# A change to a kernel

A Trainium2 kernel in raw Bass. Each change is traced through the code before it is run; then its result is given, and at the end why.

## The inputs

From the reference program:

~~~python
D_MODEL = 1024
BATCH = 1
SEQ = 128
DEPTH = 1
DEC_BATCH = 1
DEC_SEQ = 512
PAST_LEN = 128
GRID_W = 64
CONV_W = 512
CONV_K = 3
RET_HEADS = 4
RET_DK = 128
RET_DV = 128
RET_W = RET_HEADS * RET_DV
MIX_W = CONV_W + RET_W
IN_COLS = 3 * CONV_W + 2 * RET_HEADS * RET_DK + 2 * RET_W
CHUNK = 128
N_GROUPS = 4
EXPERTS_PER_GROUP = 8
N_EXPERTS = N_GROUPS * EXPERTS_PER_GROUP
TOP_K_INNER = 2
D_EXPERT = 256
ROPE_BASE = 10000.0
EPS = 1e-6
kernel_name = "hybrid_conv_retention_hmoe_diffusion_step"
_drawn_inputs = setup_inputs
def setup_inputs(seed: int = 0) -> dict:
    key = jax.random.key(seed)
    ks = jax.random.split(key, 24)
    f32 = jnp.float32
    nrm = lambda k, shape, s: jax.random.normal(k, shape, f32) * s
    base_decay = jnp.linspace(math.log(1.0 / 32.0), math.log(1.0 / 512.0), RET_HEADS, dtype=f32)
    st_shape = (DEC_BATCH, DEPTH, RET_HEADS, RET_DK, RET_DV)
    return {
        "x_prompt": nrm(ks[0], (BATCH, SEQ, D_MODEL), 1.0),
        "x_sample": nrm(ks[1], (DEC_BATCH, DEC_SEQ, D_MODEL), 1.0),
        "state_ret_fwd": nrm(ks[2], st_shape, 0.5),
        "state_ret_bwd": nrm(ks[3], st_shape, 0.5),
        "c": nrm(ks[4], (DEC_BATCH, D_MODEL), 1.0),
        "c_ctx": nrm(ks[5], (D_MODEL,), 1.0),
        "norm_mix_g": 1.0 + nrm(ks[6], (DEPTH, D_MODEL), 0.02),
        "norm_ffn_g": 1.0 + nrm(ks[7], (DEPTH, D_MODEL), 0.02),
        "w_ada": nrm(ks[8], (DEPTH, D_MODEL, 6 * D_MODEL), 0.5 * D_MODEL ** -0.5),
        "b_ada": nrm(ks[9], (DEPTH, 6 * D_MODEL), 0.02),
        "w_in": nrm(ks[10], (DEPTH, D_MODEL, IN_COLS), D_MODEL ** -0.5),
        "conv_w": nrm(ks[11], (DEPTH, CONV_K, CONV_W), CONV_K ** -0.5),
        "ret_decay_fwd": base_decay[None, :] + nrm(ks[12], (DEPTH, RET_HEADS), 0.01),
        "ret_decay_bwd": base_decay[None, :] + nrm(ks[13], (DEPTH, RET_HEADS), 0.01),
        "w_out": nrm(ks[14], (DEPTH, MIX_W, D_MODEL), MIX_W ** -0.5),
        "w_router_group": nrm(ks[15], (DEPTH, D_MODEL, N_GROUPS), D_MODEL ** -0.5),
        "b_router_group": nrm(ks[16], (DEPTH, N_GROUPS), 0.01),
        "w_router_expert": nrm(ks[17], (DEPTH, D_MODEL, N_EXPERTS), D_MODEL ** -0.5),
        "b_router_expert": nrm(ks[18], (DEPTH, N_EXPERTS), 0.01),
        "w_gate_e": nrm(ks[19], (DEPTH, N_EXPERTS, D_MODEL, D_EXPERT), D_MODEL ** -0.5),
        "w_up_e": nrm(ks[20], (DEPTH, N_EXPERTS, D_MODEL, D_EXPERT), D_MODEL ** -0.5),
        "w_down_e": nrm(ks[21], (DEPTH, N_EXPERTS, D_EXPERT, D_MODEL), D_EXPERT ** -0.5),
        "final_norm_g": 1.0 + nrm(ks[22], (D_MODEL,), 0.02),
    }
def setup_inputs(seed=0):
    import zlib
    import numpy as np
    out = dict(_drawn_inputs(seed))
    spreads = {}
    factors = {'state_ret_fwd': 3.157,
     'state_ret_bwd': 3.066,
     'norm_ffn_g': 4.75,
     'b_router_group': 8.0,
     'b_router_expert': 8.0,
     'final_norm_g': 2.825}
    for name, (base, spread) in spreads.items():
        noise = np.random.default_rng([zlib.crc32(name.encode()), seed]).standard_normal(out[name].shape)
        drawn = base * np.exp(spread * noise) if base else spread * noise
        out[name] = __import__('jax').numpy.asarray(drawn.astype(out[name].dtype))
    for name, factor in factors.items():
        out[name] = (out[name] * factor).astype(out[name].dtype)
    return out
~~~

## The kernel

This version passes the check below. Parts that the changes do not touch are left out, as marked.

~~~python
from contextlib import ExitStack
import numpy as np
import concourse.bass as bass
from concourse import mybir
P = 128
D = 1024
KT = D // P
NT = 5
TOK = NT * P
LAT = TOK - P
GRID_W = 64
CB = 4
HEADS = 4
DH = 128
W = HEADS * DH
SL = 512
EXPERTS = 32
GROUPS = 4
PER_GROUP = 8
DE = 256
# ... lines 21 to 23 left out
PAIRS = EXPERTS // 2
EPS = 1e-6
RING = 4
NSLOT = 6
SLOT = KT * 2 * DE + 2 * D
# ... lines 29 to 31 left out
IN_ORDER = (1, 2, 0, 3, 4, 5, 6)
FIRST_EXPERT_ITEM = ADA_ALL + N_IN + 2
ADA_ORDER = (0, 2, 1, 3)
X_PARTS = (slice(0, 1), slice(1, 3), slice(3, 5))
# ... lines 36 to 41 stand in the diff
QUARTER = SL // 4
PIECE = KT * QUARTER
# ... lines 44 to 47 left out
HALF_TOK = TOK // 2
SLOTS = (3, None, 1, 2) + (0, 1, 2, 0, 1, 2, 0) + (1, 2, 0, 3, 1, 2, 0, 3) + (1, 2)
E_SLOTS = (1, 2, 0, 4, 3, 5)
# ... lines 51 to 61 left out
CONSTS = {}
def const_table():
    i = np.arange(P, dtype=np.float64)
    parts = {}
    parts["ident"] = np.eye(P)
# ... lines 67 to 69 left out
    rows = np.zeros((P, len(ROW_MODS), 2))
    rows[0:SUM_ROWS] = parts["sel_pair"][0:SUM_ROWS, None, :]
    for n in range(len(ROW_MODS)):
        rows[SUM_ROWS + n, n, :] = 1.0
# ... lines 74 to 112 left out
def layer(nc, a, y_prompt, y_sample, new_f, new_b):
    kept_w = a["c_kept"].shape[1]
    early_w = a["c_early"].shape[1]
    xn2_rows = nc.dram_tensor("expert_in_rows", (TOK, D), F32, kind="Internal").ap()
# ... lines 117 to 119 left out
    x1_rows = nc.dram_tensor("residual_rows", (TOK, D), F32, kind="Internal").ap()
    with ExitStack() as ctx:
        def sb(name, shape, dt=F32):
            return ctx.enter_context(nc.sbuf_tensor(name, shape, dt))
        def sem(name):
            return ctx.enter_context(nc.semaphore(name))
        bank = [ctx.enter_context(nc.psum_tensor(f"bank{b}", [P, SL], F32)) for b in range(8)]
# ... lines 127 to 155 left out
        stat = sb("stat", [P, 4, NT])
# ... lines 157 to 169 left out
        def k(name):
            lo, hi = CONSTS[name]
            return kept[:, lo:hi]
        ident = k("ident")
# ... lines 174 to 184 left out
        def e(name):
            lo, hi = CONSTS[name]
# ... lines 187 to 194 left out
        rows = [arena_b[:, 2 * D * c:2 * D * c + 2 * D].rearrange("p (s n) -> p s n", s=2) for c in range(4)]
# ... lines 196 to 198 left out
        xn2 = [arena_a[:, D * ((t + 3) % NT):D * ((t + 3) % NT) + D] for t in range(NT)]
# ... lines 200 to 206 left out
        def tagged(t, j):
            lo = 128 + EXPERTS * (2 * t + j)
# ... lines 209 to 211 left out
        xe = arena_c[:, 0:2048].rearrange("p (b n) -> p b n", b=2)
# ... lines 213 to 229 left out
        got = flat[:, 0:2 * NT * D].rearrange("p (t j n) -> p t j n", t=NT, j=2)
        outb = flat[:, 2 * NT * D:(2 * NT + 2) * D].rearrange("p (b n) -> p b n", b=2)
        sq7 = flat[:, (2 * NT + 2) * D:(2 * NT + 3) * D]
        g_fin = arena_b[:, 4352:4352 + D]
        ring_in = [sem(f"ring_in{s}") for s in range(NSLOT)]
        down_in = [sem(f"down_in{s}") for s in range(NSLOT)]
        ada_second_in, first_in, one_added, scale_sum = (sem(n) for n in ("ada_second_in", "first_in", "one_added", "scale_sum"))
        c_in, b_ada_in, kept_in, small_in = sem("c_in"), sem("b_ada_in"), sem("kept_in"), sem("small_in")
        x_in = [sem(f"x_in{n}") for n in range(3)]
        decay_in, g_mix_in = sem("decay_in"), sem("g_mix_in")
        state_in, gffn_in, gfin_in = sem("state_in"), sem("gffn_in"), sem("gfin_in")
        cs_zero, cs_ready = sem("cs_zero"), sem("cs_ready")
        mod_mm, mod_ev, modrow_mm, modcol_mm, modrow_ev, mod_out = (sem(n) for n in (
            "mod_mm", "mod_ev", "modrow_mm", "modcol_mm", "modrow_ev", "mod_out0"))
        mod_out = [mod_out] + [sem(f"mod_out{c}") for c in range(1, 4)]
        b_late_in = sem("b_late_in")
        rows_in = [sem(f"rows_in{c}") for c in range(4)]
        scale2_ready = sem("scale2_ready")
        col_ready = sem("col_ready")
        ssq_done, ms_done, root_done, rstd_done = (sem(n) for n in ("ssq_done", "ms_done", "root_done", "rstd_done"))
        diag_ready, xT_mm, xT_act, xT_dve, xn_act, xn_dve = (sem(n) for n in (
            "diag_ready", "xT_mm", "xT_act", "xT_dve", "xn_act", "xn_dve"))
        xn_hi_ready, xn_lo_ready, w_hi_ready, w_lo_ready, quarter_mm, x_again, low_mm = (sem(n) for n in (
            "xn_hi_ready", "xn_lo_ready", "w_hi_ready", "w_lo_ready", "quarter_mm", "x_again", "low_mm"))
        dec_e, dec_u, dec_ln, dec_lg, dec_act, dec_done = (sem(n) for n in (
            "dec_e", "dec_u", "dec_ln", "dec_lg", "dec_act", "dec_done"))
        proj_mm, conv_c_ev, conv_h_ev, conv_b_ev = (sem(n) for n in ("proj_mm", "conv_c_ev", "conv_h_ev", "conv_b_ev"))
        qkvg_ev, rope_done = sem("qkvg_ev"), sem("rope_done")
        kd_ready, st_mm, st_ready, new_out = sem("kd_ready"), sem("st_mm"), sem("st_ready"), sem("new_out")
        qkT_mm, kT_ev, qT_ev, sc_mm, sm_ready, o_mm = (sem(n) for n in (
            "qkT_mm", "kT_ev", "qT_ev", "sc_mm", "sm_ready", "o_mm"))
        osq_done, oms_done, oroot_done, yr_ready, yT_mm, yT_ev = (sem(n) for n in (
            "osq_done", "oms_done", "oroot_done", "yr_ready", "yT_mm", "yT_ev"))
# ... lines 263 to 270 stand in the diff
        xe_in = [sem("xe_in0"), sem("xe_in1")]
# ... lines 272 to 280 stand in the diff
        step = sem("dve_step")
        ada_v = a["w_ada"][0].rearrange("(p k) n -> p k n", k=KT)
# ... lines 283 to 293 left out
        def landed(eng, item):
# ... lines 295 to 297 left out
            eng.wait_ge(ring_in[slot_of(item)], 16 * SLOTS[:item + 1].count(SLOTS[item]))
        def wide(item):
            if SLOTS[item] is None:
                return ada_second
            return ring[:, slot_of(item), 0:KT * SL].rearrange("p (k n) -> p k n", k=KT)
        early_uses = [SLOTS.count(s) for s in range(NSLOT)]
        e_slot = E_SLOTS
# ... lines 305 to 330 left out
        def expert_slot(s):
            if s == RING + 1:
                return x_flat
            return ring[:, s, :] if s < RING else arena_ab[:, 0:SLOT]
# ... lines 335 to 347 stand in the diff
                return
            kind, s = items[before[-1]]
# ... lines 350 to 359 left out
        def _(sp):
# ... lines 361 to 367 left out
            sp.dma_start(modsum[SUM_ROWS:BIASED_ROWS, :],
                         a["b_ada"].rearrange("a (s n) -> (a s) n", n=SL)[ROW_MODS[0]:ROW_MODS[-1] + 1, :]).then_inc(b_ada_in, 16)
            def gate_up_weights(s, gate_src, up_src):
                sp.dma_start(w_gate(s), gate_src).then_inc(ring_in[s], 16)
                sp.dma_start(w_up(s), up_src).then_inc(ring_in[s], 16)
            def down_weights(s, down_src):
# ... lines 374 to 376 left out
                else:
                    whole = expert_slot(s)[:, 2 * KT * DE:SLOT].rearrange("p (h n) -> p h n", h=2)
                    sp.dma_start(whole, down_src).then_inc(down_in[s], 16)
            for n in (0, 1, ADA_FIRST, 2, 3):
                if n == ADA_FIRST:
                    lo = SL * IN_ORDER[0]
                    sp.dma_start(wide(n)[:, 0:HALF_K, :], win_v[:, 0:HALF_K, lo:lo + SL]).then_inc(first_in, 16)
                else:
                    lo = SL * ADA_ORDER[n]
                    sp.dma_start(wide(n), ada_v[:, :, lo:lo + SL]).then_inc(ada_second_in if n == 1 else ring_in[slot_of(n)], 16)
            lo = SL * IN_ORDER[0]
            sp.dma_start(wide(ADA_FIRST)[:, HALF_K:KT, :], win_v[:, HALF_K:KT, lo:lo + SL]).then_inc(ring_in[slot_of(ADA_FIRST)], 16)
            sp.dma_start(early, a["c_early"]).then_inc(decay_in, 16)
            for n, (kind, s) in enumerate(items):
# ... lines 391 to 393 left out
                if kind == "ada":
                    src = ada_v[:, :, SL * s:SL * s + SL]
                elif kind == "in":
                    src = win_v[:, :, SL * IN_ORDER[s]:SL * IN_ORDER[s] + SL]
                else:
                    src = wout_v[:, :, SL * s:SL * s + SL]
                sp.dma_start(wide(n), src).then_inc(ring_in[slot_of(n)], 16)
# ... lines 401 to 404 left out
            gv = a["w_gate_e"][0].rearrange("e (p k) n -> e p k n", k=KT)
            uv = a["w_up_e"][0].rearrange("e (p k) n -> e p k n", k=KT)
            dv = a["w_down_e"][0].rearrange("e (p h) n -> e p h n", h=2)
            def gate_up_of(n):
                gate_up_weights(e_slot[n % NSLOT], gv[n], uv[n])
            def down_of(n):
                down_weights(e_slot[n % NSLOT], dv[n])
            sp.wait_ge(o_mm, NT)
            sp.wait_ge(yT_mm, NT)
            sp.wait_ge(modrow_ev, len(ROW_MODS))
            for n in (0, 1, 2, 4):
# ... lines 416 to 443 stand in the diff
            gate_up_of(4)
            for n in range(NSLOT, EXPERTS):
                sp.wait_ge(gu_mm, n - NSLOT + 1)
                gate_up_of(n)
                sp.wait_ge(down_mm, n - NSLOT + 1)
                down_of(n)
            sp.wait_ge(gu_mm, EXPERTS - 2)
            kept_rows = x1_rows.rearrange("(t p) n -> p t n", p=P)
# ... lines 452 to 457 stand in the diff
                with sp.Fori(0, count) as m:
                    for j in range(2):
# ... lines 460 to 462 left out
                        gate_up_weights(e_slot[j], gv[ex].rearrange("e p k n -> (e p) k n"),
                                        uv[ex].rearrange("e p k n -> (e p) k n"))
                        down_weights(e_slot[j], dv[ex].rearrange("e p h n -> (e p) h n"))
# ... lines 466 to 478 stand in the diff
        def _(pool):
            pool.dma_start(mix_cols[:, :], a["mix_cols"]).then_inc(g_mix_in, 16)
# ... lines 481 to 483 left out
            for p_ in range(PIECES):
# ... lines 485 to 494 left out
                if p_ == 5:
# ... lines 496 to 499 left out
                    pool.dma_start(b_router[:, 0:GROUPS], a["b_router_group"].partition_broadcast(P)).then_inc(small_in, 16)
                    pool.dma_start(b_router[:, GROUPS:], a["b_router_expert"].partition_broadcast(P)).then_inc(small_in, 16)
# ... lines 502 to 507 left out
            for d, dst in enumerate((new_f, new_b)):
                pool.dma_start(dst[0, 0].rearrange("h d e -> d h e"),
# ... lines 510 to 513 left out
            def rows_back(c):
                if c == 3:
                    for half in range(2):
                        pool.dma_start(second_gate[BLK * half:BLK * half + BLK, :, :],
                                       mod_rows[c][:, SL * half:SL * half + SL].partition_broadcast(BLK)).then_inc(rows_in[c], 16)
                else:
                    pool.dma_start(rows[c], mod_rows[c].partition_broadcast(P)).then_inc(rows_in[c], 16)
# ... lines 521 to 526 left out
            for n, s in enumerate(LATE_MODS):
                pool.dma_start(late_sum[n][SUM_ROWS:SUM_ROWS + 1, :],
                               a["b_ada"].rearrange("a (s n) -> (a s) n", n=SL)[s:s + 1, :]).then_inc(b_late_in, 16)
            pool.dma_start(g_ffn, a["norm_ffn_g"].partition_broadcast(P)).then_inc(gffn_in, 16)
            pool.wait_ge(mod_out[2], 16)
            rows_back(2)
            pool.wait_ge(mod_out[1], 16)
# ... lines 534 to 544 stand in the diff
            def result_rows_out(n, p_, column):
                pool.wait_ge(y_ev, n + 1)
# ... lines 547 to 552 left out
            for m in range(PAIRS + 1):
# ... lines 554 to 557 left out
                    pool.wait_ge(row_out_ready, 1)
                    continue
# ... lines 560 to 566 stand in the diff
                pool.wait_ge(idx_ov_ready, 1)
                for m in range(OVB // 2 - 1):
# ... lines 569 to 577 left out
        def _(act):
            act.dma_start(decay[:, 0, 0:4], a["ret_decay_fwd"].partition_broadcast(P)).then_inc(decay_in, 16)
            act.dma_start(decay[:, 0, 4:8], a["ret_decay_bwd"].partition_broadcast(P)).then_inc(decay_in, 16)
# ... lines 581 to 584 left out
            def inverse_roots(n, tiles):
                act.wait_ge(ms_done, n + 1)
                act.activation(stat[:, 2, tiles], stat[:, 1, tiles], ACT.Sqrt).then_inc(root_done, 1)
            for t in range(NT):
# ... lines 589 to 592 left out
                act.activation(xs[:, t % 2, :], x[:, t, :], ACT.Square, accum_out=stat[:, 0, t:t + 1]).then_inc(ssq_done, 1)
                if t in (0, 2, 4):
                    inverse_roots(t // 2, X_PARTS[t // 2])
            for t in range(NT):
                act.wait_ge(xT_mm, 2 * t + 2)
                act.activation(xnT[:, 4:8, P * t:P * t + P], bank[5 + 2 * (t % 2)][:, :].rearrange("p (k t) -> p k t", k=4),
                               ACT.Copy).then_inc(xT_act, 1)
            def high_unit(h):
# ... lines 601 to 607 left out
                act.activation(unit_part(w_hi, h), unit_source(h), ACT.Copy).then_inc(w_hi_ready, 1)
            def high_part(piece):
# ... lines 610 to 613 left out
                act.activation(as_piece(w_hi[piece % 2], piece), piece_of(w, piece), ACT.Copy).then_inc(w_hi_ready, 1)
# ... lines 615 to 617 left out
            for kt in range(KT):
# ... lines 619 to 627 left out
                act.activation(xn_hi[:, kt, :], xnT[:, kt, :], ACT.Copy).then_inc(xn_hi_ready, 1)
# ... lines 629 to 686 left out
            def keys_T(t):
# ... lines 688 to 690 left out
                act.activation(kT, bank[1][:, :], ACT.Copy).then_inc(kT_ev, 1)
            def mod_sum(s):
# ... lines 693 to 696 left out
                act.activation(modsum[0:SUM_ROWS, :], bank[6][0:SUM_ROWS, :], ACT.Copy).then_inc(mod_ev, 1)
            def late_mod_sum(n):
                act.wait_ge(mod_mm, LATE_MODS[n] + 1)
                act.activation(late_sum[n][0:SUM_ROWS, :], bank[2 - 2 * n][0:SUM_ROWS, :], ACT.Copy).then_inc(mod_ev, 1)
            def late_mod_row(n):
                act.wait_ge(modrow_mm, LATE_MODS[n] - ADA_FIRST + 1)
                act.activation(late_row[96:98, n, :], bank[3][96:98, :], ACT.Copy).then_inc(modrow_ev, 1)
            def mod_row(s):
# ... lines 705 to 707 left out
                act.activation(modrow[32 * c:32 * c + 2, n % 2, :], bank[7][32 * c:32 * c + 2, :], ACT.Copy).then_inc(modrow_ev, 1)
            keys_T(0)
            for t in range(NT):
# ... lines 711 to 720 left out
                act.activation(yretT[:, t, :, :], bank[5][:, :].rearrange("p (m t) -> p m t", m=CB),
                               ACT.Copy).then_inc(yT_ev, 1)
# ... lines 723 to 726 left out
            for t in range(NT):
                act.wait_ge(x1_ready, 2 * t + 2)
                if t >= 1:
                    act.wait_ge(ssq2_done, t)
                act.activation(square, x[:, t, :], ACT.Square, accum_out=stat[:, 0, t:t + 1]).then_inc(ssq2_done, 1)
                act.wait_ge(ms2_done, t + 1)
                act.activation(stat[:, 2, t:t + 1], stat[:, 1, t:t + 1], ACT.Sqrt).then_inc(root2_done, 1)
# ... lines 734 to 737 left out
                for half in range(2):
                    act.wait_ge(xn2T_mm, 2 * t + half + 1)
                    act.activation(xn2T[:, t % 2, 4 * half:4 * half + 4, :],
                                   bank[4 + half][:, :].rearrange("p (k t) -> p k t", k=4), ACT.Copy).then_inc(xn2T_ev, 1)
# ... lines 742 to 746 left out
            def silu(n, p_):
                act.wait_ge(gu_mm, n + 1)
                act.activation(sgate[BLK:2 * BLK, p_, :], bank[2 + p_][0:BLK, 0:DE], ACT.Silu).then_inc(silu_done, 1)
            def hidden_evacuate(n, p_):
                act.wait_ge(ht_mm, n + 1)
                act.activation(hidT[:, p_, :, :], bank[4 + p_][:, 0:2 * BLK].rearrange("p (c s) -> p c s", c=2),
                               ACT.Copy).then_inc(ht_ready, 1)
            act.wait_ge(exp_in, 1)
# ... lines 755 to 762 stand in the diff
            count = act.value_load(ov_tab[0:1, OVB:OVB + 1], min_val=0, max_val=OVB // 2 - 1)
            with act.If(count > 0):
                with act.Fori(0, count) as m:
                    for j in range(2):
# ... lines 767 to 780 stand in the diff
            def mod_slice(s, item, out):
                landed(pe, item)
# ... lines 783 to 822 left out
            def conv_step(piece, kt, w):
                for g in range(2):
                    cols = slice(HALF_TOK * g, HALF_TOK * g + HALF_TOK)
# ... lines 826 to 868 left out
            for piece in range(CONV_PIECES, PIECES):
# ... lines 870 to 872 left out
                for t in range(NT):
# ... lines 874 to 878 left out
                    cols = slice(P * t, P * t + P)
# ... lines 880 to 928 left out
            for t in range(NT):
# ... lines 930 to 936 left out
                for h in range(HEADS):
                    cols = slice(DH * h, DH * h + DH)
# ... lines 939 to 953 left out
                for h in range(HEADS):
                    last = pe.transpose(bank[5][:, P * h:P * h + P], q[:, t, DH * h:DH * h + DH], ident)
# ... lines 956 to 961 left out
            def project(t, half):
# ... lines 963 to 965 left out
                if n >= 4:
                    pe.wait_ge(x1_ready, n - 3)
# ... lines 968 to 972 left out
            def router_T(t):
                pe.wait_ge(xn2_ready, t + 1)
# ... lines 975 to 981 stand in the diff
                pe.wait_ge(xn2T_ev, 2 * t + 2)
                if t >= 1:
# ... lines 984 to 988 left out
            def ranks(t):
                pe.wait_ge(chosen, t + 1)
                if t >= 1:
                    pe.wait_ge(placed, t)
                both = rt[:, BOTH + EXPERTS * (t % 2):BOTH + EXPERTS * (t % 2) + EXPERTS]
                pe.matmul(bank[7][:, 0:32], k("before"), both, start=True, stop=True)
                pe.matmul(bank[7][:, 32:64], k("ones").broadcast_to([P, P]), both, start=True, stop=True).then_inc(rank_mm, 1)
            def slots(t):
                pe.wait_ge(placed, t + 1)
                cols = slice(64 + PAIRS * t, 64 + PAIRS * t + PAIRS)
                for j in range(2):
                    mine = tagged(t, j).rearrange("p (e two) -> p two e", two=2)
                    for half in range(2):
                        last = pe.matmul(bank[7][BLK * half:BLK * half + BLK, cols], hit(t, j), mine[:, half, :],
                                         start=(j == 0), stop=(j == 1))
                last.then_inc(slot_mm, 1)
            pe.wait_ge(small_in, 16 * 8)
            for t in range(NT):
# ... lines 1007 to 1017 left out
                if t >= 3:
                    slots(t - 3)
                if t >= 2:
                    ranks(t - 2)
            def late_mod(n, steps):
                s = LATE_MODS[n]
                if steps[0] == 0:
                    pe.wait_ge(x1_ready, 2 * NT - 2 + n)
# ... lines 1026 to 1040 left out
                pe.matmul(bank[3][96:98, :], k("sel_rows")[0:SUM_ROWS + 1, 0:2], late_sum[n][0:SUM_ROWS + 1, :],
                          start=True, stop=True).then_inc(modrow_mm, 1)
# ... lines 1043 to 1051 stand in the diff
            ranks(NT - 1)
            slots(NT - 1)
            late_mod_row(1)
            def out_table():
                pe.wait_ge(tags_ready, 1)
                for t in range(NT):
                    cols = slice(2 * EXPERTS * min(t, 1), 2 * EXPERTS * min(t, 1) + 2 * EXPERTS)
                    for j in range(2):
                        for half in range(2):
                            last = pe.matmul(bank[6][BLK * half:BLK * half + BLK, cols], hit(t, j), tag_out[:, t, j, :],
                                             start=(t < 2 and j == 0), stop=(t in (0, NT - 1) and j == 1))
# ... lines 1063 to 1069 stand in the diff
                for kt in range(KT):
                    lhs = xeT[:, pair, kt, BLK * p_:BLK * p_ + BLK]
                    pe.matmul(bank[2 + p_][0:BLK, 0:DE], lhs, w_gate(s)[:, kt, :], start=(kt == 0), stop=(kt == KT - 1))
                    if hid_before is not None and kt == KT - 1:
                        pe.wait_ge(hid_done, hid_before)
                    last = pe.matmul(bank[2 + p_][BLK:2 * BLK, 0:DE], lhs, w_up(s)[:, kt, :],
                                     start=(kt == 0), stop=(kt == KT - 1))
                last.then_inc(gu_mm, 1)
            def hidden_T(p_):
                for c in range(2):
                    last = pe.transpose(bank[4 + p_][:, BLK * c:BLK * c + BLK], hid[0:BLK, p_, P * c:P * c + P],
                                        ident[0:BLK, 0:BLK])
                last.then_inc(ht_mm, 1)
            def down(s, p_, hid_next=None):
                for c in range(2):
                    for half in range(2):
                        if hid_next is not None and c == 1 and half == 1:
                            pe.wait_ge(hid_done, hid_next)
                        last = pe.matmul(bank[6 + p_][BLK * half:BLK * half + BLK, :], hidT[:, p_, c, :],
                                         w_down(s, c)[:, SL * half:SL * half + SL], start=(c == 0), stop=(c == 1))
# ... lines 1090 to 1092 left out
            def finish(n):
                pe.wait_ge(ht_ready, n + 1)
                if n == 0:
                    pe.wait_ge(row_out_ready, 1)
                if n >= 2:
                    pe.wait_ge(y_ev, n - 1)
                s = e_slot[n % NSLOT]
                pe.wait_ge(down_in[s], 16 * down_parts(s) * (n // NSLOT + 1))
# ... lines 1101 to 1106 stand in the diff
                    pe.wait_ge(hid_done, n - 1)
# ... lines 1108 to 1120 stand in the diff
            finish(EXPERTS - 1)
            pe.wait_ge(routed, 1)
            count = pe.value_load(ov_tab[0:1, OVB:OVB + 1], min_val=0, max_val=OVB // 2 - 1)
            with pe.If(count > 0):
                pe.wait_ge(ht_ready, EXPERTS)
                pe.wait_ge(ov_tags_ready, 1)
                for n in range(2 * NT):
                    lo = 64 * (1 + min(n // 2, 1))
                    for half in range(2):
                        pe.matmul(bank[5][BLK * half:BLK * half + BLK, lo:lo + 2 * OVB], hit_ov[:, n, :], tag_ov[:, n, :],
# ... lines 1131 to 1138 left out
                with pe.Fori(0, count) as m:
# ... lines 1140 to 1142 left out
                    for j in range(2):
                        s = e_slot[j]
                        pe.wait_ge(ring_in[s], m * 32 + (16 * early_uses[s] + 32 * (EXPERTS // NSLOT + 2)))
                        pe.wait_ge(down_in[s], m * 16 + 16 * (EXPERTS // NSLOT + 2))
                        gate_up(s, j, 0, None if j == 0 else m * 2 + (EXPERTS + 1))
                    for j in range(2):
                        hidden_T(j)
# ... lines 1150 to 1155 stand in the diff
            def then(ins):
                steps[0] += 1
                ins.then_inc(step, 1)
                dve.wait_ge(step, steps[0])
            def tt(out, in0, in1, op):
                return dve.tensor_tensor(out, in0, in1, op)
            dve.memset(cs[:, :, :], 0.0).then_inc(cs_zero, 1)
            dve.wait_ge(kept_in, 16)
            for n, tiles in enumerate(X_PARTS):
                dve.wait_ge(ssq_done, tiles.stop)
                dve.tensor_scalar(stat[:, 1, tiles], stat[:, 0, tiles], 1.0 / D, EPS, ALU.mult, ALU.add).then_inc(ms_done, 1)
                dve.wait_ge(root_done, n + 1)
                dve.reciprocal(stat[:, 3, tiles], stat[:, 2, tiles]).then_inc(rstd_done, 1)
                dve.wait_ge(rstd_done, n + 1)
                for t in range(tiles.start, tiles.stop):
                    dve.tensor_scalar(diag[:, t, :], ident, stat[:, 3, t:t + 1], None, ALU.mult).then_inc(diag_ready, 1)
# ... lines 1172 to 1180 left out
            def columns(half):
                src = bank[7 if half else 2]
                part = slice(HALF_K * half, HALF_K * half + HALF_K)
                pair = lambda at: src[:, at + 2 * HALF_K * half:at + 2 * HALF_K * half + 2 * HALF_K].rearrange("p (k s) -> p k s", s=2)
                dve.wait_ge(modcol_mm, 2 * half + 2)
                both = lambda cols: cols[:, part].rearrange("p (k a) -> p k a", a=1).broadcast_to([P, HALF_K, 2])
# ... lines 1187 to 1227 left out
            for m in range(CB):
                dve.wait_ge(proj_mm, CB + m + 1)
                dve.wait_ge(conv_c_ev, CB)
                for g in range(2):
                    cols = slice(HALF_TOK * g, HALF_TOK * g + HALF_TOK)
# ... lines 1233 to 1237 left out
            for m in range(CB):
# ... lines 1239 to 1247 left out
                for g in range(2):
                    cols = slice(HALF_TOK * g, HALF_TOK * g + HALF_TOK)
# ... lines 1250 to 1257 left out
            for n in range(2 * (NT - 1)):
                dst = (q, kk)[n // (NT - 1)]
# ... lines 1260 to 1332 left out
            def residual(t, half):
                n = 2 * t + half
                cols = slice(SL * half, SL * half + SL)
                dve.wait_ge(wout_mm, n + 1)
                if n:
                    dve.wait_ge(x1_ready, n)
                then(tt(part, bank[n % 4][:, :], rows[0][:, min(t, 1), cols], ALU.mult))
                tt(x[:, t, cols], x[:, t, cols], part, ALU.add).then_inc(x1_ready, 1)
            def second_norm(t):
                dve.wait_ge(x1_ready, 2 * t + 2)
                dve.wait_ge(scale2_ready, 1)
                dve.wait_ge(ssq2_done, t + 1)
                dve.tensor_scalar(stat[:, 1, t:t + 1], stat[:, 0, t:t + 1], 1.0 / D, EPS, ALU.mult, ALU.add).then_inc(ms2_done, 1)
# ... lines 1346 to 1356 stand in the diff
                return ap.rearrange("p (a m) -> p a m", a=1).broadcast_to([P, n, ap.shape[1]])
            eq4, eq8, top = rt[:, 100:104], rt[:, 104:112], rt[:, 112:113]
# ... lines 1359 to 1374 left out
            def choose(t):
# ... lines 1376 to 1386 left out
                for j, oh in enumerate((oh1, oh2)):
                    then(tt(choice(j, t).rearrange("p (g j) -> p g j", g=GROUPS), row_over(oh, GROUPS), over(ohg, PER_GROUP),
                            ALU.mult))
                tt(both(t), choice(0, t), choice(1, t), ALU.add).then_inc(chosen, 1)
            def place(t):
                dve.wait_ge(rank_mm, t + 1)
# ... lines 1393 to 1399 left out
                last.then_inc(placed, 1)
# ... lines 1401 to 1422 left out
            tt(rt[:, 60:65], rt[:, 170:175], rt[:, 165:170], ALU.subtract).then_inc(exp_in, 1)
# ... lines 1424 to 1434 left out
            def hidden(p_):
                tt(hid[0:BLK, p_, :].rearrange("p (c q) -> p q c", c=2),
                   sgate[BLK:2 * BLK, p_, :].rearrange("p (q c) -> p q c", c=2),
                   bank[2 + p_][BLK:2 * BLK, 0:DE].rearrange("p (q c) -> p q c", c=2), ALU.mult).then_inc(hid_done, 1)
            flat2 = lambda lo: rt[:, lo:lo + NT * EXPERTS]
# ... lines 1440 to 1446 left out
            per = lambda lo: rt[:, lo:lo + 2 * NT]
# ... lines 1448 to 1459 left out
                    then(tt(te(scratch), te(flat2(CHOICE[j])), row_over(jump, NT), ALU.mult))
                    then(dve.tensor_reduce(start2[:, :, j], te(scratch), X, ALU.add))
# ... lines 1462 to 1468 stand in the diff
                then(dve.scalar_tensor_tensor(out=block_no, in0=rt[:, 2450:2460], scalar=-1.0, in1=past, op0=ALU.add, op1=ALU.add))
                then(dve.tensor_scalar(past, past, 0.0, float(-FAR), ALU.is_equal, ALU.mult))
# ... lines 1471 to 1476 left out
            def weights():
                dve.wait_ge(exp_out, 1)
# ... lines 1479 to 1509 left out
            def results(n, p_):
                dve.wait_ge(down_mm, n + 1)
                if n >= 2:
                    dve.wait_ge(y_out[p_], 16 * (n // 2))
                tt(ysb[:, p_, :], bank[6 + p_][:, :], gate_row[:, p_, :], ALU.mult).then_inc(y_ev, 1)
            def block_table():
# ... lines 1516 to 1524 left out
                dve.tensor_copy(ov_tab[:, :], tab).then_inc(routed, 1)
# ... lines 1526 to 1529 left out
            for half in range(2):
# ... lines 1531 to 1536 stand in the diff
                    dve.wait_ge(xe_mm, n + 3)
                    rows_evacuate((n // 2 + 1) % 2, n % 2)
# ... lines 1539 to 1545 stand in the diff
                    overflow_counts()
                elif n == 2:
# ... lines 1548 to 1550 left out
            results(EXPERTS - 1, (EXPERTS - 1) % 2)
            count = dve.value_load(ov_tab[0:1, OVB:OVB + 1], min_val=0, max_val=OVB // 2 - 1)
            with dve.If(count > 0):
                def ov(ins, n):
                    ins.then_inc(ov_step, 1)
                    dve.wait_ge(ov_step, n)
# ... lines 1557 to 1580 left out
                for m in range(OVB // 2 - 1):
                    with dve.If(count > m):
# ... lines 1583 to 1588 left out
                        for j in range(2):
# ... lines 1590 to 1595 left out
                            results(n, j)
                dve.wait_ge(ov_rows_ready, 1)
            dve.wait_ge(gfin_in, 16)
            dve.wait_ge(routed, 1)
            dve.wait_ge(x1_back, 16 * 2)
            def combine(t):
# ... lines 1602 to 1624 stand in the diff
        "b_ada", "w_in", "conv_w", "ret_decay_fwd", "ret_decay_bwd", "w_out", "w_router_group", "b_router_group",
        "w_router_expert", "b_router_expert", "w_gate_e", "w_up_e", "w_down_e", "final_norm_g"]
def kernel(**inputs):
# ... lines 1628 to 1631 left out
    arrays["in_final_norm_g"] = arrays["in_final_norm_g"].reshape(1, D)
    columns = [inputs["norm_mix_g"].reshape(D), inputs["b_ada"].reshape(6, D)[0], inputs["b_ada"].reshape(6, D)[1]]
# ... lines 1634 to 1638 left out
    outs = [nc.dram_tensor(f"out_{i}", s, mybir.dt.from_np(np.dtype(d)), kind="ExternalOutput").ap()
            for i, (s, d) in enumerate(_OUTS)]
    layer(nc, a, *outs)
    r = run(nc, [arrays], core_ids=[0])
    return tuple(r.results[0][f"out_{i}"] for i in range(len(_OUTS)))
~~~

## The check

Each version is built for the chip and then run in the instruction-level simulator with its race detector on. The run must end, and the outputs must be finite and agree with the reference within bounds. A version can fail by a data race, a semaphore race, a deadlock, NaN or inf, wrong values, a read of memory that it has not written, or a refusal by the build. The simulator fills memory that was never written with NaN and refuses most reads of bytes that still belong to an earlier tile.

## Change 1, to the kernel above

~~~diff
--- before.py
+++ after.py
@@ -36,6 +36,9 @@
 MOD_TURNS = ((4, 5), (6,), (7,), (8,), (9,))
 LATE_MODS = (10, 11)
 ROW_MODS = (4, 5, 6, 7, 8, 9)
+PE_SUMS = (1, 3)
+LOAD_ORDER = (1, 0, 3, 2, 4)
+NORM_ORDER = (0, 1, 2, 4, 3)
 SUM_ROWS = 98
 BIASED_ROWS = SUM_ROWS + len(ROW_MODS)
 FAR = 65536
@@ -263,8 +266,9 @@
         wout_mm, x1_ready = sem("wout_mm"), sem("x1_ready")
         ssq2_done, ms2_done, root2_done, xn2_ready, xn2T_mm, xn2T_ev, rt_mm, lg_ready = (sem(n) for n in (
             "ssq2_done", "ms2_done", "root2_done", "xn2_ready", "xn2T_mm", "xn2T_ev", "rt_mm", "lg_ready"))
-        exp_in, exp_out, chosen, rank_mm, placed, routed, xs_out = (sem(n) for n in (
-            "exp_in", "exp_out", "chosen", "rank_mm", "placed", "routed", "xs_out"))
+        exp_in, exp_out, chosen, rank_mm, placed, routed = (sem(n) for n in (
+            "exp_in", "exp_out", "chosen", "rank_mm", "placed", "routed"))
+        xs_out = [sem(f"xs_out{n}") for n in range(3)]
         slot_mm, idx_ready, ov_slot_mm, idx_ov_ready = (sem(n) for n in ("slot_mm", "idx_ready", "ov_slot_mm", "idx_ov_ready"))
         tags_ready, table_mm, row_out_ready, ov_tags_ready, ov_rows_ready = (sem(n) for n in (
             "tags_ready", "table_mm", "row_out_ready", "ov_tags_ready", "ov_rows_ready"))
@@ -272,9 +276,10 @@
         xe_mm, xe_ready, gu_mm, silu_done, hid_done, ht_mm, ht_ready, down_mm, y_ev = (sem(n) for n in (
             "xe_mm", "xe_ready", "gu_mm", "silu_done", "hid_done", "ht_mm", "ht_ready", "down_mm", "y_ev"))
         y_out = [sem("y_out0"), sem("y_out1")]
-        y_all, ov_step, x1_out, x1_back = sem("y_all"), sem("ov_step"), sem("x1_out"), sem("x1_back")
+        sum_mm, x2_act = sem("sum_mm"), sem("x2_act")
+        y_all, ov_step, x1_out, x1_back = sem("y_all"), sem("ov_step"), [sem(f"x1_out{n}") for n in range(3)], sem("x1_back")
         got_in = [sem(f"got_in{t}") for t in range(NT)]
-        x2_ready = [sem(f"x2_ready{t}") for t in range(NT)]
+        x2_ready = sem("x2_ready")
         ssq3_done, ms3_done, root3_done, out_ready = (sem(n) for n in (
             "ssq3_done", "ms3_done", "root3_done", "out_ready"))
         stored = [sem("stored0"), sem("stored1")]
@@ -335,13 +340,16 @@
         def w_gate(s):
             return expert_slot(s)[:, 0:KT * DE].rearrange("p (k n) -> p k n", k=KT)
         def w_up(s):
-            return expert_slot(s)[:, KT * DE:2 * KT * DE].rearrange("p (k n) -> p k n", k=KT)
+            lo = 3 * D if s == RING else KT * DE
+            return expert_slot(s)[:, lo:lo + KT * DE].rearrange("p (k n) -> p k n", k=KT)
         def w_down(s, c):
+            if s == RING and c == 0:
+                return expert_slot(s)[:, 2 * D:3 * D]
             if s == RING + 1 and c == 1:
                 return arena_b[:, 4352:4352 + D]
             return expert_slot(s)[:, 2 * KT * DE + D * c:2 * KT * DE + D * c + D]
         def down_parts(s):
-            return 2 if s == RING + 1 else 1
+            return 2 if s >= RING else 1
         def released(eng, slot, item):
             before = [n for n in range(item) if SLOTS[n] == slot]
             if not before:
@@ -416,28 +424,41 @@
                 down_of(n)
             def residual_rows_out(t):
                 sp.wait_ge(x1_ready, 2 * t + 2)
-                sp.dma_start(x1_rows[P * t:P * t + P, :], x[:, t, :]).then_inc(x1_out, 16)
-            for t in range(NT - 1):
-                residual_rows_out(t)
+                sp.dma_start(x1_rows[P * t:P * t + P, :], x[:, t, :]).then_inc(x1_out[t // 2], 16)
+            def residual_rows_away(tiles):
+                sp.wait_ge(x1_out[tiles[0] // 2], 16 * len(tiles))
+                sp.wait_ge(xn2_ready, tiles[-1] + 1)
+            def normed_rows_away(tiles):
+                sp.wait_ge(xs_out[tiles[0] // 2], 16 * len(tiles))
+                sp.wait_ge(xn2T_mm, 2 * tiles[-1] + 2)
+            def gate_of(n):
+                sp.dma_start(w_gate(e_slot[n]), gv[n]).then_inc(ring_in[e_slot[n]], 16)
+            def up_of(n):
+                sp.dma_start(w_up(e_slot[n]), uv[n]).then_inc(ring_in[e_slot[n]], 16)
+            residual_rows_out(0)
+            residual_rows_out(1)
+            residual_rows_away((0, 1))
+            gate_of(5)
+            normed_rows_away((0, 1))
+            up_of(3)
+            residual_rows_out(2)
+            residual_rows_out(3)
             released(sp, e_slot[0], FIRST_EXPERT_ITEM)
             gate_up_of(0)
-            sp.wait_ge(x1_out, 16 * (NT - 1))
-            sp.wait_ge(xn2_ready, NT - 1)
-            gate_up_of(5)
+            residual_rows_away((2, 3))
+            up_of(5)
+            normed_rows_away((2, 3))
+            gate_of(3)
             released(sp, e_slot[1], FIRST_EXPERT_ITEM)
             gate_up_of(1)
             residual_rows_out(NT - 1)
             released(sp, e_slot[2], FIRST_EXPERT_ITEM)
             gate_up_of(2)
-            sp.wait_ge(xs_out, 16 * NT)
-            sp.wait_ge(xn2T_mm, 2 * NT)
-            sp.wait_ge(x1_ready, 2 * NT)
+            residual_rows_away((NT - 1,))
+            down_of(5)
+            normed_rows_away((NT - 1,))
             sp.wait_ge(wout_mm, 2 * NT)
-            gate_up_of(3)
             down_of(3)
-            sp.wait_ge(x1_out, 16 * NT)
-            sp.wait_ge(xn2_ready, NT)
-            down_of(5)
             released(sp, e_slot[4], FIRST_EXPERT_ITEM)
             sp.wait_ge(xe_in[0], 16)
             sp.wait_ge(xe_in[1], 16)
@@ -452,6 +473,7 @@
             sp.dma_start(x[:, 0:4, :], kept_rows[:, 0:4, :]).then_inc(x1_back, 16)
             sp.wait_ge(down_mm, EXPERTS - 2)
             sp.dma_start(x[:, 4, :], kept_rows[:, 4, :]).then_inc(x1_back, 16)
+            sp.dma_start(g_fin, a["final_norm_g"].partition_broadcast(P)).then_inc(gfin_in, 16)
             sp.wait_ge(routed, 1)
             count = sp.value_load(ov_tab[0:1, OVB:OVB + 1], min_val=0, max_val=OVB // 2 - 1)
             with sp.If(count > 0):
@@ -466,13 +488,13 @@
             sp.wait_ge(y_out[0], count * 16 + 8 * EXPERTS)
             sp.wait_ge(y_out[1], count * 16 + 8 * EXPERTS)
             sp.sem_inc(y_all, 1)
-            for t in range(NT):
+            for t in LOAD_ORDER:
                 for j in range(2):
                     sp.dma_start(got[:, t, j, :], y_rows[j * TOK + P * t:j * TOK + P * t + P, :]).then_inc(got_in[t], 16)
-            for t in range(NT):
-                sp.wait_ge(out_ready, t + 1)
+            for n, t in enumerate(NORM_ORDER):
+                sp.wait_ge(out_ready, n + 1)
                 dst = y_prompt[0] if t == 0 else y_sample[0, P * (t - 1):P * t, :]
-                sp.dma_start(dst, outb[:, t % 2, :]).then_inc(stored[t % 2], 16)
+                sp.dma_start(dst, outb[:, n % 2, :]).then_inc(stored[n % 2], 16)
             sp.wait_ge(stored[0], 16 * 3)
             sp.wait_ge(stored[1], 16 * 2)
         @block.gpsimd
@@ -534,11 +556,12 @@
             rows_back(1)
             for t in range(NT):
                 pool.wait_ge(xn2_ready, t + 1)
-                pool.dma_start(xn2_rows[P * t:P * t + P, :], xn2[t]).then_inc(xs_out, 16)
+                pool.dma_start(xn2_rows[P * t:P * t + P, :], xn2[t]).then_inc(xs_out[t // 2], 16)
             def gather_rows(p_, column):
                 pool.indirect_dma_start(xe[:, p_, :], None, xn2_rows, bass.IndirectOffsetOnAxis(ap=column, axis=0),
                                         bounds_check=TOK - 1, oob_is_err=False).then_inc(xe_in[p_], 16)
-            pool.wait_ge(xs_out, 16 * NT)
+            for n, tiles in enumerate((2, 2, 1)):
+                pool.wait_ge(xs_out[n], 16 * tiles)
             pool.wait_ge(ssq2_done, NT)
             pool.wait_ge(xn2_ready, NT)
             pool.wait_ge(idx_ready, 1)
@@ -560,7 +583,6 @@
                 for p_ in range(2):
                     n = 2 * (m - 1) + p_
                     result_rows_out(n, p_, row_out[:, n:n + 1])
-            pool.dma_start(g_fin, a["final_norm_g"].partition_broadcast(P)).then_inc(gfin_in, 16)
             pool.wait_ge(routed, 1)
             count = pool.value_load(ov_tab[0:1, OVB:OVB + 1], min_val=0, max_val=OVB // 2 - 1)
             with pool.If(count > 0):
@@ -755,8 +777,10 @@
             act.activation(rt[:, 40:60], rt[:, 20:40], ACT.Exp)
             act.activation(rt[:, 65:70], rt[:, 60:65], ACT.Exp).then_inc(exp_out, 1)
             for n in range(EXPERTS):
+                if n == EXPERTS - 1:
+                    hidden_evacuate(n - 1, (n - 1) % 2)
                 silu(n, n % 2)
-                if n >= 1:
+                if 1 <= n < EXPERTS - 1:
                     hidden_evacuate(n - 1, (n - 1) % 2)
             hidden_evacuate(EXPERTS - 1, (EXPERTS - 1) % 2)
             act.wait_ge(routed, 1)
@@ -767,14 +791,21 @@
                         silu(m * 2 + (EXPERTS + j), j)
                     for j in range(2):
                         hidden_evacuate(m * 2 + (EXPERTS + j), j)
-            for t in range(NT):
-                if t == 0:
+            for n, t in enumerate(NORM_ORDER):
+                if n == 0:
                     act.wait_ge(y_all, 1)
-                act.wait_ge(x2_ready[t], 1)
-                if t >= 1:
-                    act.wait_ge(ssq3_done, t)
+                if t in PE_SUMS:
+                    m = PE_SUMS.index(t)
+                    act.wait_ge(sum_mm, m + 1)
+                    for half in range(2):
+                        act.activation(x[:, t, SL * half:SL * half + SL], bank[2 * m + half][:, :], ACT.Copy).then_inc(x2_act, 1)
+                    act.wait_ge(x2_act, 2 * m + 2)
+                else:
+                    act.wait_ge(x2_ready, t // 2 + 1)
+                if n >= 1:
+                    act.wait_ge(ssq3_done, n)
                 act.activation(sq7, x[:, t, :], ACT.Square, accum_out=stat[:, 0, t:t + 1]).then_inc(ssq3_done, 1)
-                act.wait_ge(ms3_done, t + 1)
+                act.wait_ge(ms3_done, n + 1)
                 act.activation(stat[:, 2, t:t + 1], stat[:, 1, t:t + 1], ACT.Sqrt).then_inc(root3_done, 1)
         @block.tensor
         def _(pe):
@@ -975,7 +1006,7 @@
                 for kt in range(KT):
                     if t >= 1 and kt % 4 == 0:
                         pe.wait_ge(xn2T_ev, 2 * t - 1 + kt // 4)
-                    last = pe.transpose(bank[4 + kt // 4][:, P * (kt % 4):P * (kt % 4) + P], xn2[t][:, P * kt:P * kt + P], ident)
+                    last = pe.transpose(bank[4 + kt // 4][:, P * (kt % 4):P * (kt % 4) + P], xn2[t][:, kt:D:KT], ident)
                     if kt % 4 == 3:
                         last.then_inc(xn2T_mm, 1)
             def router(t):
@@ -1043,9 +1074,9 @@
             late_mod(0, range(KT))
             late_mod(1, range(HALF_K))
             router_T(NT - 1)
-            slots(NT - 3)
             ranks(NT - 2)
             router(NT - 1)
+            slots(NT - 3)
             slots(NT - 2)
             late_mod(1, range(HALF_K, KT))
             late_mod_row(0)
@@ -1063,7 +1094,7 @@
                 last.then_inc(table_mm, 1)
             def rows_T(p_, tiles):
                 for kt in tiles:
-                    last = pe.transpose(bank[kt // 4][:, P * (kt % 4):P * (kt % 4) + P], xe[:, p_, P * kt:P * kt + P], ident)
+                    last = pe.transpose(bank[kt // 4][:, P * (kt % 4):P * (kt % 4) + P], xe[:, p_, kt:D:KT], ident)
                     if kt % 4 == 3:
                         last.then_inc(xe_mm, 1)
             def gate_up(s, p_, pair, hid_before=None):
@@ -1101,6 +1132,10 @@
                 down(s, n % 2)
             for n in range(EXPERTS):
                 s, p_, pair = e_slot[n % NSLOT], n % 2, (n // 2) % 2
+                if n == EXPERTS - 1:
+                    pe.wait_ge(hid_done, n)
+                    hidden_T(1 - p_)
+                    finish(n - 1)
                 pe.wait_ge(ring_in[s], 16 * early_uses[s] + 32 * (n // NSLOT + 1))
                 pe.wait_ge(xe_ready, 2 * (n // 2) + 2)
                 if n >= 2:
@@ -1108,13 +1143,13 @@
                 gate_up(s, p_, pair)
                 if n == 0:
                     out_table()
-                if n >= 1:
+                if 1 <= n < EXPERTS - 1:
                     pe.wait_ge(hid_done, n)
                     hidden_T(1 - p_)
                 if n // 2 + 1 < PAIRS:
                     pe.wait_ge(xe_in[1 - pair], 16 * ((n // 2 + 1) // 2 + 1))
                     rows_T(1 - pair, range(4 * p_, 4 * p_ + 4))
-                if n >= 1:
+                if 1 <= n < EXPERTS - 1:
                     finish(n - 1)
             pe.wait_ge(hid_done, EXPERTS)
             hidden_T((EXPERTS - 1) % 2)
@@ -1150,6 +1185,15 @@
                         pe.wait_ge(ht_ready, m * 2 + (EXPERTS + 1 + j))
                         pe.wait_ge(y_ev, m * 2 + (EXPERTS - 1 + j))
                         down(e_slot[j], j, m * 2 + (EXPERTS + 2) if j == 0 else None)
+            pe.wait_ge(x1_back, 16 * 2)
+            for m, t in enumerate(PE_SUMS):
+                pe.wait_ge(got_in[t], 32)
+                for half in range(2):
+                    cols = slice(SL * half, SL * half + SL)
+                    pe.matmul(bank[2 * m + half][:, :], ident, x[:, t, cols], start=True, stop=False)
+                    pe.matmul(bank[2 * m + half][:, :], ident, got[:, t, 0, cols], start=False, stop=False)
+                    last = pe.matmul(bank[2 * m + half][:, :], ident, got[:, t, 1, cols], start=False, stop=True)
+                last.then_inc(sum_mm, 1)
         @block.vector
         def _(dve):
             steps = [0]
@@ -1346,11 +1390,9 @@
                 dve.wait_ge(root2_done, t + 1)
                 then(dve.reciprocal(stat[:, 3, t:t + 1], stat[:, 2, t:t + 1]))
                 side = min(t, 1)
-                as_qk = lambda r: r.rearrange("p (q k) -> p q k", q=P)
-                dst = xn2[t].rearrange("p (k q) -> p q k", q=P)
-                then(dve.scalar_tensor_tensor(out=dst, in0=as_qk(x[:, t, :]), scalar=stat[:, 3, t:t + 1],
-                                              in1=as_qk(rows[2][:, side, :]), op0=ALU.mult, op1=ALU.mult))
-                tt(dst, dst, as_qk(rows[1][:, side, :]), ALU.add).then_inc(xn2_ready, 1)
+                then(dve.scalar_tensor_tensor(out=xn2[t], in0=x[:, t, :], scalar=stat[:, 3, t:t + 1],
+                                              in1=rows[2][:, side, :], op0=ALU.mult, op1=ALU.mult))
+                tt(xn2[t], xn2[t], rows[1][:, side, :], ALU.add).then_inc(xn2_ready, 1)
             def over(ap, n):
                 return ap.rearrange("p (t a) -> p t a", a=1).broadcast_to([P, ap.shape[1], n])
             def row_over(ap, n):
@@ -1462,7 +1504,8 @@
             def overflow_slots():
                 mine, past, place_in, block_no = rt[:, RANKED:RANKED + 2 * NT], per(1100), per(1110), per(1120)
                 grid = rt[:, 1130:1130 + 2 * NT * MAX_SPLIT].rearrange("p (n m) -> p n m", m=MAX_SPLIT)
-                dve.wait_ge(xs_out, 16 * NT)
+                for n, tiles in enumerate((2, 2, 1)):
+                    dve.wait_ge(xs_out[n], 16 * tiles)
                 then(tt(grid, over(mine, MAX_SPLIT), row_over(k("splits"), 2 * NT), ALU.is_ge))
                 then(dve.tensor_reduce(past, grid, X, ALU.add))
                 then(dve.scalar_tensor_tensor(out=place_in, in0=past, scalar=float(-BLK), in1=mine, op0=ALU.mult, op1=ALU.add))
@@ -1531,6 +1574,8 @@
                 dve.wait_ge(xe_mm, half + 1)
                 rows_evacuate(0, half)
             for n in range(EXPERTS):
+                if n == EXPERTS - 1:
+                    results(n - 1, (n - 1) % 2)
                 dve.wait_ge(silu_done, n + 1)
                 hidden(n % 2)
                 if n // 2 + 1 < PAIRS:
@@ -1539,7 +1584,7 @@
                 if n == 0:
                     out_rows()
                     dve.wait_ge(rows_in[3], 32)
-                if n >= 1:
+                if 1 <= n < EXPERTS - 1:
                     results(n - 1, (n - 1) % 2)
                 gate_rows(n % 2, g_lat[:, n:n + 1], g_ctx[:, n:n + 1])
                 if n == 0:
@@ -1602,23 +1647,27 @@
                 g0, g1 = got[:, t, 0, :], got[:, t, 1, :]
                 dve.wait_ge(got_in[t], 32)
                 then(tt(g0, g0, g1, ALU.add))
-                tt(x[:, t, :], x[:, t, :], g0, ALU.add).then_inc(x2_ready[t], 1)
-            def final_norm(t):
-                dve.wait_ge(ssq3_done, t + 1)
+                tt(x[:, t, :], x[:, t, :], g0, ALU.add).then_inc(x2_ready, 1)
+            def final_norm(n):
+                t = NORM_ORDER[n]
+                dve.wait_ge(ssq3_done, n + 1)
                 dve.tensor_scalar(stat[:, 1, t:t + 1], stat[:, 0, t:t + 1], 1.0 / D, EPS, ALU.mult, ALU.add).then_inc(ms3_done, 1)
-                dve.wait_ge(root3_done, t + 1)
+                dve.wait_ge(root3_done, n + 1)
                 then(dve.reciprocal(stat[:, 3, t:t + 1], stat[:, 2, t:t + 1]))
-                if t >= 2:
-                    dve.wait_ge(stored[t % 2], 16 * (t // 2))
-                dve.wait_ge(x2_ready[t], 1)
-                dve.scalar_tensor_tensor(out=outb[:, t % 2, :], in0=x[:, t, :], scalar=stat[:, 3, t:t + 1], in1=g_fin,
+                if n >= 2:
+                    dve.wait_ge(stored[n % 2], 16 * (n // 2))
+                if t in PE_SUMS:
+                    dve.wait_ge(x2_act, 2 * PE_SUMS.index(t) + 2)
+                else:
+                    dve.wait_ge(x2_ready, t // 2 + 1)
+                dve.scalar_tensor_tensor(out=outb[:, n % 2, :], in0=x[:, t, :], scalar=stat[:, 3, t:t + 1], in1=g_fin,
                                          op0=ALU.mult, op1=ALU.mult).then_inc(out_ready, 1)
             combine(0)
-            combine(1)
-            for t in range(NT):
-                if t + 2 < NT:
-                    combine(t + 2)
-                final_norm(t)
+            combine(2)
+            final_norm(0)
+            combine(4)
+            for n in range(1, NT):
+                final_norm(n)
 _OUTS = [((1, P, D), "float32"), ((1, LAT, D), "float32"), ((1, 1, HEADS, DH, DH), "float32"),
          ((1, 1, HEADS, DH, DH), "float32")]
 _INS = ["x_prompt", "x_sample", "state_ret_fwd", "state_ret_bwd", "c", "c_ctx", "norm_mix_g", "norm_ffn_g", "w_ada",
~~~

### Trace

1. Hunks in order.
- Constants `PE_SUMS`, `LOAD_ORDER`, `NORM_ORDER`.
- `xs_out` and `x1_out` become three semaphores each; `x2_ready` becomes one; `sum_mm` and `x2_act` are new.
- Slot `RING` (4, `arena_ab`): `w_up` moves to 3072:5120, `w_down(4,0)` to 2048:3072, `down_parts(4)` becomes 2.
- SP: gate, up and down loads of slots 4 and 5 are issued in pieces; the `g_fin` load moves from POOL to SP; `got` loads and stores are reordered.
- POOL: split `xs_out`.
- ACT: last expert reordered; copies of banks 0-3 into `x`.
- PE: strided transposes; `slots(NT - 3)` moved; last expert reordered; identity matmuls into banks 0-3.
- DVE: `xn2` written unpermuted; split waits; `results(30)` earlier; new tail order.

2. Slot 4 layout. `SLOT` = 8·2·256 + 2048 = 6144. `xn2[t]` sits at `D * ((t + 3) % NT)` of `arena_a`: tiles 2,3 at 0:2048, tile 4 at 2048:3072, tiles 0,1 at 3072:5120. The definition of `arena_ab` is left out; the old wait on `xs_out` before `gate_up_of(3)` fits slot 4 lying over `arena_a`. `up_of(3)` (3072:5120) follows `normed_rows_away((0, 1))`: `xs_out[0]` ≥ 32, `xn2T_mm` ≥ 4. `gate_of(3)` (0:2048) follows `xs_out[1]` ≥ 32, `xn2T_mm` ≥ 8. `down_of(3)` follows `xs_out[2]` ≥ 16, `xn2T_mm` ≥ 10, `wout_mm` ≥ 10. Each semaphore is waited at its full total, so early completions cannot fill a count. The dropped `x1_ready` ≥ 10 is restated by `residual_rows_out(4)`. What `arena_a` held earlier is fenced by the DVE writes of `xn2`, which precede `xn2_ready`.

3. Does the loader follow the new layout? The hunk list does not touch `down_weights`. Its printed `else` writes `expert_slot(s)[:, 2 * KT * DE:SLOT]` = 4096:6144 with one increment of 16. For slot 4 that range would overwrite half of the new `w_up`, leave 2048:3072 unloaded, and give `down_in[4]` 16 per use, while `finish(3)` waits for `16 * down_parts(s) * 1` = 32; the next increment, `down_of(9)`, waits on `down_mm` ≥ 4, a cycle. The branch condition is in lines 374 to 376, left out: three lines, room for a condition, a loop over c and one DMA. Whether it tests `down_parts(s)` or `s == RING + 1` is not visible, so this stays open.

4. Slot 5 (`x_flat`). Gate 0:2048 is x tiles 0,1; up is tiles 2,3; down c=0 is tile 4. `gate_of(5)` follows `x1_out[0]` ≥ 32 and `xn2_ready` ≥ 2. ACT's Square of `x[:, t]` is covered because `second_norm` waits `ssq2_done` ≥ t+1 before `xn2_ready`. `up_of(5)` needs `x1_out[1]` ≥ 32 and `xn2_ready` ≥ 4; `down_of(5)` needs `x1_out[2]` ≥ 16 and `xn2_ready` ≥ 5. `ring_in[4]` and `ring_in[5]` each still receive 32 for the first use, matching `32 * (n // NSLOT + 1)`.

5. Can the earlier SP waits close a cycle? SP now blocks on `xs_out[0]` and `xn2T_mm` ≥ 4 before `gate_up_of(0)`. Those come from POOL, DVE and PE work on tiles 0,1, whose weights SP issued before `sp.wait_ge(o_mm, NT)`. No printed line of that phase waits on an expert load.

6. The `g_fin` move. `g_fin` = `arena_b[:, 4352:4352 + D]` is also `w_down(5, 1)`. Slot 5 serves experts 5, 11, 17, 23, 29. The DMA follows `sp.wait_ge(down_mm, EXPERTS - 2)`: 30 increments, so experts 0..29 have finished `down`. Overflow blocks use `e_slot[0]`, `e_slot[1]` = slots 1, 2. DVE keeps `dve.wait_ge(gfin_in, 16)` before the first read.

7. Permutation. Before, `dst` stored feature q·8+k at column k·128+q and the transpose read columns 128·kt onward, which are features q·8+kt. Now `xn2` is natural and `kt:D:KT` picks features kt + 8q, q = 0..127: 128 columns, the same set, matching weights viewed `(p k) n`. `xe` is gathered from `xn2_rows`, also natural, and `rows_T` changed alike. The step of 8 elements stays inside the partition row; the PSUM output is still contiguous fp32.

8. `slots(2)` after `router(4)`. PE order: `router_T(4)`, `ranks(3)`, `router(4)`, `slots(2)`, `slots(3)`. `ranks(3)` waits `chosen` ≥ 4 and `placed` ≥ 3, which is the wait `slots(2)` had. Is a DVE read of bank 7 open while `slots(2)` writes it? Earlier `slots(2)` ran before `ranks(3)`, when `place(3)` could not have started. Now `rank_mm` = 4 is raised first, and `place(3)` (`dve.wait_ge(rank_mm, t + 1)`) reads the ranks in `bank[7][:, 0:64]`. `slots(2)` writes `bank[7]` columns 96:112 on partitions `BLK * half` onward, all quadrants if BLK is 64, and waits only `placed` ≥ 3. The Trainium skill, "PSUM — Partial Sum Buffer", states that two engines on one bank and quadrant collide even at different addresses. The only new fence could be `router(4)`: it waits `xn2T_ev` ≥ 10 and, for t ≥ 1, something in lines 984 on, left out. With `lg_ready` ≥ 4 as that wait, tile 3's logits precede `choose(3)` and therefore `place(3)`, so it does not cover. `xn2T_ev` ≥ 10 descends from `xn2_ready` ≥ 5; it covers only if DVE issues `second_norm(4)` after `place(3)`. But `router_T(4)`, which waits `xn2_ready` ≥ 5, stands before `ranks(3)` on PE, so `second_norm(4)` must precede `place(3)` on DVE or the passing kernel would hang. Hence nothing printed orders `place(3)` against `slots(2)`; `placed` ≥ 4 is first awaited in `slots(3)`. Unless the hidden router wait is on `placed`, the PE write and the DVE read of bank 7 are unordered.

9. Can the overlap happen the other way round, harmlessly? `place(3)` starts as `rank_mm` reaches 4, while `router(4)` may still wait for ACT's evacuation. `place(3)` may finish first in time, but no semaphore says so. In the main loop `slots(t - 3)` comes before `ranks(t - 2)`, and that order is what gave the fence.

10. Last expert, n = 31. PE: `hid_done` ≥ 31, `hidden_T(0)`, `finish(30)` (`ht_ready` ≥ 31, `y_ev` ≥ 29), then `gate_up`. ACT: `hidden_evacuate(30)` needs `ht_mm` ≥ 31, then `silu(31)`. DVE: `results(30)` needs `down_mm` ≥ 31, then `silu_done` ≥ 32. The chain is acyclic and increments keep expert order.

11. Tail. PE waits `x1_back` ≥ 32 and `got_in[t]` ≥ 32, writes banks 0,1 (t=1) and 2,3 (t=3), each `start=True` first, 512 fp32 columns. Earlier readers of those banks precede `y_out`, which SP awaits before the `got` loads. ACT copies after `sum_mm`, then waits `x2_act` = 2, 4. `x2_ready` counts 1, 2, 3 for tiles 0, 2, 4 = `t // 2 + 1`, one incrementing engine. DVE: `combine(4)` precedes `final_norm(3)`. `stored[0]` gets n = 0, 2, 4 (48), `stored[1]` 32, as awaited.

12. Weighing. Step 8 is met first: in the routing phase, a TensorE write to bank 7 with no printed order against DVE's read in `place(3)`. It depends on the detector treating disjoint columns of a bank as a conflict and on the hidden router wait. The forecast is a data race on bank 7.

Verdict before the run: it fails with a data race (chance of passing: 36 in 100).

### Result

The version failed with a data race.

~~~text
PsumBankConflict: PSUM bank conflict (core 0): DVE READ(bank7) and the earlier PE WRITE(bank7) both use PSUM bank 7, partitions 0-31, and nothing orders them: the earlier instruction is PE instruction #1551 and engine DVE is only synchronized with PE instructions through #1542.
Prior Instruction I-3213 :  PE Matmult wait:S[placed]>=3 out=[dt.float32@bank7_set+96:[[512, 64], [1, 16]]] in=[dt.float32@b_ada_rows_set+256:[[512, 128], [2, 16]], dt.float32@modsum_set+256:[[512, 128], [1, 64]]] start_tensor_calc=True stop_tensor_calc=False tile_size=(128, 64) tile_position=(0, 0) 
Current Instruction I-5208 : DVE TensorTensor wait:S[rank_mm]>=4 out=[dt.float32@arena_cd_set+2912:[[5120, 128], [1, 32]]] in=[dt.float32@bank7_set:[[512, 128], [1, 32]], dt.float32@arena_cd_set+4576:[[5120, 128], [1, 32]]] op=AluOpType.add  update:S[dve_step]++1
~~~

## Trying a fix

Step 8 found it: PE #1551, waiting `placed` >= 3 and writing bank 7 from column 96, is `slots(2)`; the DVE read of columns 0:32, waiting `rank_mm` >= 4, is `place(3)`. DVE knows PE only through #1542. Awaiting `placed` >= 4 before `slots(2)` keeps the new order.

~~~diff
--- before.py
+++ after.py
@@ -1077,4 +1077,5 @@
             ranks(NT - 2)
             router(NT - 1)
+            pe.wait_ge(placed, NT - 1)
             slots(NT - 3)
             slots(NT - 2)
~~~

`place(3)` raises the fourth `placed` with its last instruction, so its bank 7 reads end before `slots(2)` writes. `ranks(3)` and `router(4)` already precede the wait, and `slots(3)` awaits the same count, so a cycle would need a hidden DVE wait on `slot_mm` >= 3 before `place(3)` ends, which is unlikely. The larger risk is step 3: left-out lines of `down_weights` may not follow `down_parts(4)`, which would fail later. Chance of passing: 74 in 100.

The patched version passed the check.

The run confirms that the added wait cures the race: `slots(2)` stays behind `router(4)`, as the change wanted, and now follows `place(3)`. The forecast's doubts about a `slot_mm` wait and `down_weights` were guesses at left-out lines; no deadlock appeared. The patched version was not run on a chip.

## Why change 1 failed

The deciding rule is in the Trainium skill, "PSUM — Partial Sum Buffer": two engines on one bank and quadrant collide even at disjoint columns. Before the change, `slots(2)` stood ahead of `ranks(3)`; matmuls complete in program order, so the increment that released `place(3)` also covered the slot writes. On a chip an overlap in time ends the run with status 1004 and mostly gives the colliding reader wrong data.

The trace in hindsight. Step 8 decided it and holds. The message settles the two doubts of step 12 about it: the left-out wait in `router(4)` does not order the pair, and disjoint columns of a bank count as a conflict. It also bears out the 64 that step 8 supposed for BLK.

Step 3's deadlock over `down_weights` rested on left-out lines. The patched version adds only one PE wait and passes, so that fault is absent. Step 2 says "Each semaphore is waited at its full total"; that is not so of `xn2T_mm`, which is awaited at 4 and 8 of 10. No harm follows, because PE alone raises it, in order. Step 2 also inferred that `arena_ab` lies over `arena_a`, step 5 rested on unprinted code, and the earlier bank readers of step 11 were partly left out; the passing run raised no objection to them.

To carry over. When an access to a shared PSUM bank is moved past the instruction whose increment releases another engine's access to that bank, check whether that program order was the only fence. Compare bank and quadrant, not columns, and find what orders the two accesses: the moved one completes before an increment that the other awaits, or it awaits the other's completion.
